# A change to a kernel

A Trainium2 kernel in raw Bass. Each change is traced through the code before it is run; then its result is given, and at the end why.

## The inputs

From the reference program:

~~~python
D_MODEL = 1024
BATCH = 1
SEQ = 256
DEPTH = 1
DEC_BATCH = 8
DEC_SEQ = 1
PAST_LEN = 1024
PAGE_SIZE = 128
CONV_WIDTH = D_MODEL // 4
CONV_K = 3
ATTN_HEAD_DIM = 64
ATTN_HEADS = (D_MODEL - CONV_WIDTH) // ATTN_HEAD_DIM
ATTN_WIDTH = ATTN_HEADS * ATTN_HEAD_DIM
D_MIX = CONV_WIDTH + ATTN_WIDTH
D_IN_PROJ = 3 * CONV_WIDTH + 3 * ATTN_WIDTH
DILATED_PATTERNS = ((128, 1), (512, 4), (2048, 16))
WINDOW_MAX = max(w for w, _ in DILATED_PATTERNS)
ATTN_SCALE = 1.0 / math.sqrt(ATTN_HEAD_DIM)
N_BUCKETS = 32
MAX_DISTANCE = WINDOW_MAX
MEM_TOKENS = 256
MEM_HEADS = 4
MEM_HEAD_DIM = D_MODEL // MEM_HEADS
MEM_WIDTH = MEM_HEADS * MEM_HEAD_DIM
MEM_SCALE = 1.0 / math.sqrt(MEM_HEAD_DIM)
N_EXPERTS = 32
TOP_K = 4
D_FF = D_MODEL
SWIGLU_LIMIT = 7.0
SWIGLU_ALPHA = 1.702
EXPERT_BLOCK = 128
LN_EPS = 1e-5
DEEPNORM_ALPHA = (2 * DEPTH) ** 0.25
DEEPNORM_BETA = (8 * DEPTH) ** -0.25
NEG_INF = -1e30
kernel_name = 'hymba_conv_dilated_attn_moe_decoder_step'
~~~

The reference program's inputs, by name, type and shape:

~~~text
x_prompt: float32 [1, 256, 1024]
x_sample: float32 [8, 1, 1024]
mem_prompt: float32 [1, 256, 1024]
cache_win_k: float32 [1, 8, 1024, 12, 64]
cache_win_v: float32 [1, 8, 1024, 12, 64]
state_conv: float32 [1, 8, 2, 256]
cache_mem_k: float32 [1, 8, 256, 4, 256]
cache_mem_v: float32 [1, 8, 256, 4, 256]
rel_bias_table: float32 [32, 12]
w_in: float32 [1, 1024, 3072]
w_conv: float32 [1, 3, 256]
w_out: float32 [1, 1024, 1024]
ln1_g: float32 [1, 1024]
ln1_b: float32 [1, 1024]
w_mem_q: float32 [1, 1024, 1024]
w_mem_k: float32 [1, 1024, 1024]
w_mem_v: float32 [1, 1024, 1024]
w_mem_o: float32 [1, 1024, 1024]
ln2_g: float32 [1, 1024]
ln2_b: float32 [1, 1024]
w_router: float32 [1, 1024, 32]
b_router: float32 [1, 32]
w_gate_up: float32 [1, 32, 1024, 2048]
b_gate_up: float32 [1, 32, 2048]
w_down: float32 [1, 32, 1024, 1024]
b_down: float32 [1, 32, 1024]
ln3_g: float32 [1, 1024]
ln3_b: float32 [1, 1024]
~~~

## The kernel

This version passes the check below. Parts that the changes do not touch are left out, as marked.

~~~python
import math
from contextlib import ExitStack
import numpy as np
import concourse.bass as bass
from concourse import mybir
F32 = mybir.dt.float32
BF16 = mybir.dt.bfloat16
I32 = mybir.dt.int32
ALU = mybir.AluOpType
ACT = mybir.ActivationFunctionType
AX = mybir.AxisListType
P = 128
D = 1024
DC = D // P
NP_ = 256
NS = 8
T = NP_ + NS
TCH = [(0, P), (P, P), (2 * P, NS)]
CW = 256
H = 12
E = 64
AW = H * E
HP = H // 2
NPROJ = 3 * CW + 3 * AW
MH = 4
MT = 256
NX = 32
TOPK = 4
SLOTS = 64
EPS = 1e-5
ALPHA = 2 ** 0.25
PAST = 1024
PATTERNS = ((128, 1), (512, 4), (2048, 16))
NEG = -1e30
RING = 12
ROWB = (4, 6, 0)
BY_DVE = 5
BY_ACT = (5, 6)
GB0, GC0, HH0, Q0, K0, V0 = 0, 2, 4, 6, 12, 18
def reach(d):
    return sum(1 for w, s in PATTERNS if 0 <= d <= w and d % s == 0)
def bucket(d):
    half = 16
    if d < half:
        return d
    f = np.log(np.float32(d) / np.float32(half)) / np.float32(math.log(2048 / half)) * np.float32(half)
    return min(half + int(f), 31)
def sample_positions():
    pos = [p for p in range(PAST) if reach(PAST - p)]
    return pos
def constants():
# ... lines 52 to 54 left out
    parts["iota"] = np.tile(np.arange(1, SLOTS + 1), (P, 2))
# ... lines 56 to 59 left out
    def column(d):
        c = np.zeros(P)
        c[bucket(max(d, 0))] = 1
        c[32] = math.log(reach(d)) if reach(d) else NEG
        return c
# ... lines 65 to 67 left out
    parts["limit"] = np.tile(np.arange(1, 5) * SLOTS, (P, 1))
# ... lines 69 to 73 left out
CONST, CONST_AT = constants()
NCONST = CONST.shape[1]
def stream():
    s = [("xp", 0), ("mp", 0)] + [("win", i) for i in range(12)]
    for i in range(4):
        s += [("qb", i), ("wk", 2 * i), ("wk", 2 * i + 1), ("wmv", i)]
    s += [("wmk", i) for i in range(4)] + [("wv", b) for b in range(NS)]
    s += [("wout", i) for i in range(4)] + [("wmq", i) for i in range(4)]
    for i in range(4):
        s += [("mqb", i), ("mk", 2 * i), ("mk", 2 * i + 1)]
    s += [("mv", b) for b in range(NS)] + [("wmo", i) for i in range(4)]
    return s
STREAM = stream()
AT = {key: n for n, key in enumerate(STREAM)}
NPRE = len(STREAM)
FILL = {1: 0, 2: 1, 4: 2, 5: 3, 7: 4, 8: 5, 10: 6, 11: 7}
PER_EXPERT = 12
def decoder_layer(nc, x_prompt, x_sample, mem_prompt, cache_win_k, cache_win_v, state_conv, cache_mem_k,
                  cache_mem_v, rel_bias_table, w_in, w_conv, w_out, ln1_g, ln1_b, w_mem_q, w_mem_k, w_mem_v,
                  w_mem_o, ln2_g, ln2_b, w_router, b_router, w_gate_up, b_gate_up, w_down, b_down, ln3_g,
                  ln3_b, const, y_prompt, y_sample, o_wk, o_wv, o_conv, o_mk, o_mv, o_sk, o_sv, o_sconv):
    ctx = ExitStack()
    with ctx:
        def sem(name):
            return ctx.enter_context(nc.semaphore(name))
        ring = ctx.enter_context(nc.sbuf_tensor("ring", [P, RING, 2048], F32))
        ARENA = 28600
        arena = ctx.enter_context(nc.sbuf_tensor("arena", [P, ARENA], F32))
        nswi = ctx.enter_context(nc.sbuf_tensor("nswi", [1, 1], I32))
        ps = ctx.enter_context(nc.psum_tensor("ps", [P, 8, 512], F32))
        psf = ps[:, :, :].rearrange("p b n -> p (b n)")
        scratch_bias = nc.dram_tensor("scratch_bias", [H, P, 384], F32, kind="Internal").ap()
        scratch_q = nc.dram_tensor("scratch_q", [NS, AW], F32, kind="Internal").ap()
        scratch_mq = nc.dram_tensor("scratch_mq", [NS, D], F32, kind="Internal").ap()
        scratch_self = nc.dram_tensor("scratch_self", [NS, H], F32, kind="Internal").ap()
        top = [0]
        def region(n):
            a = top[0]
            top[0] += n
            assert top[0] <= ARENA, top[0]
            return a
        def view(a, *dims):
            n = int(np.prod(dims))
            v = arena[:, a:a + n]
            if len(dims) == 2:
                return v.rearrange("p (a b) -> p a b", a=dims[0])
            if len(dims) == 3:
                return v.rearrange("p (a b c) -> p a b c", a=dims[0], b=dims[1])
            return v
        a_const = region(NCONST)
        cst = view(a_const, NCONST)
        def con(name):
            a, n = CONST_AT[name]
            return cst[:, a:a + n]
# ... lines 128 to 131 left out
        def tiny(n):
            a = cut[0]
            cut[0] += n
            assert cut[0] <= 700
            return small[:, a:a + n]
# ... lines 137 to 193 left out
        xTe = view(m0, DC, P)
# ... lines 195 to 212 left out
        cmax, over, lim4 = view(m2 + 798 + T, 1), view(m2 + 799 + T, 1), view(m2 + 800 + T, 4)
        g3 = view(m2 + 804 + T, 2, D)
        assert m2 + 804 + T + 2 * D <= a_bias + D
        extra = [view(a, 2048) for a in (a_memT, a_memv, a_lg, a_bias + D)]
        yo = view(a_memT, 3, D)
        landed = [sem(f"landed{s}") for s in range(RING)]
        landed_extra = [sem(f"landed_extra{i}") for i in range(4)]
# ... lines 220 to 289 left out
        s_nsw = sem("s_nsw")
# ... lines 291 to 315 left out
        def loads(n):
            return {"wk": 3, "wv": 3, "qb": 0, "mqb": 0}.get(STREAM[n][0], 1)
        def landed_at(n):
            return 16 * sum(loads(m) for m in range(n % RING, n + 1, RING))
        LBASE = [16 * sum(loads(m) for m in range(s, NPRE, RING)) for s in range(RING)]
        def arrived(eng, key):
            n = AT[key]
            if key[0] in ("qb", "mqb"):
                if key[0] == "qb":
                    eng.wait_ge(s_spread, 16 * (key[1] + 1))
                else:
                    eng.wait_ge(s_mq[key[1]], 16)
                return
            eng.wait_ge(landed[n % RING], landed_at(n))
        def slot(key):
            return ring[:, AT[key] % RING, :]
        def quarters(key):
            return slot(key).rearrange("p (k n) -> p k n", k=4)
        def halves(key):
            return slot(key).rearrange("p (k n) -> p k n", k=2)
        DENSE = ["win"] * 6 + ["wmv"] * 2 + ["wmk"] * 2 + ["wout"] * 2 + ["wmq"] * 2 + ["wmo"] * 2
        GROUP0 = {w: DENSE.index(w) for w in ("win", "wmv", "wmk", "wout", "wmq", "wmo")}
        TILE0 = {"win": 0, "wmv": 24, "wmk": 28, "wout": 32, "wmq": 40, "wmo": 48}
        def reader_done(eng, n):
            what, i = STREAM[n]
            if what == "xp":
                eng.wait_ge(s_xT, DC)
            elif what == "mp":
                eng.wait_ge(s_mT, DC)
            elif what in GROUP0:
                if i % 2 == 0:
                    eng.wait_ge(s_half, GROUP0[what] + i // 2 + 1)
                else:
                    per = 2 if what in ("wmv", "wmk") else 4
                    eng.wait_ge(s_dn, TILE0[what] + per * (i // 2 + 1))
            elif what == "qb":
                eng.wait_ge(s_kq, 2 * i + 2)
            elif what == "wk":
                eng.wait_ge(s_kr, i + 1)
            elif what == "mqb":
                if 2 * i < BY_DVE:
                    eng.wait_ge(s_kr2, min(2 * i + 2, BY_DVE))
                if 2 * i + 1 >= BY_DVE:
                    eng.wait_ge(s_kq, NS + 2 * i + 2 - BY_DVE)
            elif what == "mk":
                if i in BY_ACT:
                    eng.wait_ge(s_ka, BY_ACT.index(i) + 1)
                else:
                    eng.wait_ge(s_kr2, min(i, BY_DVE) + 1)
            else:
                eng.wait_ge(s_sav, i // 4 + 1 + (2 if what == "mv" else 0))
        def expert_slot(a, i):
            if i < 4 and a == 0:
                return extra[i]
            return ring[:, (NPRE + (i - 4 if i >= 4 else 8 + i)) % RING, :]
        def expert_landed(a, i):
            if i < 4 and a == 0:
                return landed_extra[i]
            return landed[(NPRE + (i - 4 if i >= 4 else 8 + i)) % RING]
        def item_arrived(eng, it, a, i):
            s = (NPRE + (i - 4 if i >= 4 else 8 + i)) % RING
            if i >= 4:
                eng.wait_ge(landed[s], 32 * it + (16 * a + 16 + LBASE[s]))
            elif a == 1:
                eng.wait_ge(landed[s], 16 * it + (16 + LBASE[s]))
            else:
                eng.wait_ge(landed_extra[i], 16 * it + 16)
        gate_rows = w_gate_up[0]
        down_rows = w_down[0]
        pos = sample_positions()
        assert pos == list(range(0, 512, 16)) + list(range(512, 896, 4)) + list(range(896, PAST))
        block = ctx.enter_context(nc.Block())
        @block.sync
        def _(sp):
            sp.dma_start(ring[:, 0, :].rearrange("p (k n) -> p k n", k=2),
                         x_prompt[0].rearrange("(k p) n -> p k n", p=P)).then_inc(landed[0], 16)
            sp.dma_start(cst, const).then_inc(s_const, 16)
            sp.dma_start(xh[0:NS, 2, :], x_sample.rearrange("b s d -> (b s) d")).then_inc(s_const, 16)
            sp.dma_start(tab[0:NX, :], rel_bias_table).then_inc(s_const, 16)
            sp.dma_start(xh[0:2 * NS, 0, 0:CW], state_conv[0].rearrange("b k c -> (b k) c")).then_inc(s_const, 16)
            for n, (what, i) in enumerate(STREAM):
# ... lines 397 to 402 left out
                if what == "mp":
                    sp.dma_start(two, mem_prompt[0].rearrange("(k p) n -> p k n", p=P)).then_inc(done, 16)
                elif what in GROUP0:
                    w = {"win": w_in, "wmk": w_mem_k, "wmv": w_mem_v, "wout": w_out, "wmq": w_mem_q,
                         "wmo": w_mem_o}[what][0]
                    r0, c0 = 512 * (i % 2), 512 * (i // 2)
                    sp.dma_start(ring[:, n % RING, :].rearrange("p (k n) -> p k n", k=4),
                                 w[r0:r0 + 512, c0:c0 + 512].rearrange("(k p) n -> p k n", p=P)).then_inc(done, 16)
                elif what in ("wk", "wv"):
                    c = (cache_win_k if what == "wk" else cache_win_v)[0, i].rearrange("s h e -> s (h e)")
                    sp.dma_start(two[0:32, 0, 0:AW],
                                 c[0:512].rearrange("(s r) n -> s r n", r=16)[:, 0, :]).then_inc(done, 16)
                    sp.dma_start(two[32:P, 0, 0:AW],
                                 c[512:896].rearrange("(s r) n -> s r n", r=4)[:, 0, :]).then_inc(done, 16)
                    sp.dma_start(two[:, 1, 0:AW], c[896:PAST]).then_inc(done, 16)
                else:
                    c = (cache_mem_k if what == "mk" else cache_mem_v)[0, i].rearrange("m h e -> m (h e)")
                    sp.dma_start(two, c.rearrange("(k p) n -> p k n", p=P)).then_inc(done, 16)
            def expert_load(e, a, i):
                dst, done = expert_slot(a, i), expert_landed(a, i)
                if i < 8:
                    src = gate_rows[bass.ds(e, 1), i * P:(i + 1) * P, :].rearrange("a p n -> (a p) n")
                    sp.dma_start(dst, src).then_inc(done, 16)
                else:
                    src = down_rows[bass.ds(e, 1), (i - 8) * 2 * P:(i - 7) * 2 * P, :].rearrange(
                        "a (k p) n -> p (a k) n", p=P)
                    sp.dma_start(dst.rearrange("p (k n) -> p k n", k=2), src).then_inc(done, 16)
            def item_read(k, i):
                if i < 7:
                    sp.wait_ge(e_wu, 7 * k + (i + 1))
                elif i == 7:
                    sp.wait_ge(e_gu, k + 1)
                elif i < 11:
                    sp.wait_ge(e_du, 3 * k + (i - 7))
                else:
                    sp.wait_ge(e_dn, k + 1)
            def pair_loads(e, it):
                for a in range(2):
                    for i in range(PER_EXPERT):
                        item_read(2 * it + a if i < 4 else 2 * it + (a + 1), i)
                        expert_load(e + a, a, i)
            sp.wait_ge(s_sc, H + MH)
            expert_load(0, 0, 0)
            sp.wait_ge(s_av, H + MH)
            sp.wait_ge(s_mst, 32)
            expert_load(0, 0, 1)
            expert_load(0, 0, 2)
            sp.wait_ge(s_sat, 4)
            expert_load(0, 0, 3)
            for i in range(PER_EXPERT):
                reader_done(sp, NPRE + i - RING)
                expert_load(i // 8, i // 8, (i + 4) % PER_EXPERT)
            for i in range(4, PER_EXPERT):
                item_read(0, i)
                expert_load(1, 1, i)
            with sp.Fori(1, NX // 2) as it:
                pair_loads(it * 2, it - 1)
            sp.wait_ge(s_nsw, 1)
            pairs = sp.value_load(nswi[0:1, 0:1], min_val=16, max_val=80)
            with sp.If(pairs > NX // 2):
                with sp.Fori(NX // 2, pairs) as it:
                    pair_loads((it % 16) * 2, it - 1)
            yp = y_prompt[0].rearrange("(k p) n -> p k n", p=P)
            for t in range(3):
                sp.wait_ge(s_yo, t + 1)
                if t < 2:
                    sp.dma_start(yp[:, t, :], yo[:, t, :]).then_inc(s_yst, 16)
                else:
# ... lines 471 to 476 left out
        def _(pool):
            nc.gpsimd.memset(tab[NX:NX + 1, :], 1.0).then_inc(s_zero, 1)
            pool.wait_ge(s_zero, 1)
            nc.gpsimd.memset(bgu, 0.0).then_inc(s_zero, 1)
            pool.wait_ge(s_const, 64)
            pool.wait_ge(s_zero, 2)
            nc.gpsimd.tensor_copy(tab8[0:NX + 1, :].rearrange("p (b h) -> p b h", b=NS),
                                  tab[0:NX + 1, :].unsqueeze(1).broadcast_to((NX + 1, NS, H))).then_inc(s_zero, 1)
            pool.dma_start(bgu[0:NX, :], b_gate_up[0]).then_inc(s_par, 16)
            with nc.allow_non_contiguous_dma(reason="columns of small parameters"):
                for k in range(3):
                    pool.dma_start(wc[:, k, :], w_conv[0, k].rearrange("(c p) -> p c", p=P)).then_inc(s_par, 16)
                for g, b, gc, bc in ((ln1_g, ln1_b, gcol[0], bcol[0]), (ln2_g, ln2_b, gcol[1], bcol[1])):
                    pool.dma_start(gc, g[0].rearrange("(c p) -> p c", p=P)).then_inc(s_par, 16)
                    pool.dma_start(bc, b[0].rearrange("(c p) -> p c", p=P)).then_inc(s_par, 16)
                pool.dma_start(brc[0:NX, :], b_router[0].rearrange("(e a) -> e a", a=1)).then_inc(s_par, 16)
            pool.dma_start(o_sconv[0, :, 0, :], state_conv[0, :, 1, :]).then_inc(s_stored, 16)
            pool.wait_ge(s_bt_out, 1)
            pool.dma_start(scratch_bias, lg[0:H, 0, 0:384].unsqueeze(1).broadcast_to((H, P, 384))).then_inc(s_bscr, 16)
            pool.wait_ge(s_bscr, 16)
            pool.dma_start(bias, bass.AP(scratch_bias.tensor, P - 1, [[383, P], [P * 384, H], [1, 256]])).then_inc(
                s_bias, 16)
            def spread(kind, src, width, i, done):
                n = AT[(kind, i)]
                reader_done(pool, n - RING)
                dst = ring[:, n % RING, 0:2 * width].rearrange("p (b n) -> p b n", b=2)
                pool.dma_start(dst, src[2 * i:2 * i + 2].unsqueeze(0).broadcast_to((P, 2, width))).then_inc(
                    done, 16)
            def products(kq, kk, width, b):
                arrived(pool, (kq, b // 2))
                arrived(pool, (kk, b))
                q = slot((kq, b // 2))[:, (b % 2) * width:(b % 2 + 1) * width]
                k = halves((kk, b))[:, :, 0:width]
                nc.gpsimd.tensor_tensor(k, k, q.unsqueeze(1).broadcast_to((P, 2, width)), ALU.mult).then_inc(
                    s_kq, 1)
# ... lines 512 to 556 left out
        def _(act):
# ... lines 558 to 560 left out
            def dense_out(n, dst, width, scale=1.0):
                act.wait_ge(s_dn, n + 1)
                nc.scalar.activation(dst, ps[:, n % 4, 0:width], ACT.Copy, scale=scale).then_inc(s_dn_out, 1)
            for n in range(24):
                dense_out(n, proj[:, n, :], T, 0.125 if Q0 <= n < K0 else 1.0)
            def expo(h, wide_):
                act.wait_ge(s_nm, h + 1)
                b = h % 2
                parts = ((0, 256), (256, 512)) if wide_ else ((0, 128), (128, 384))
                for c, (a, z) in enumerate(parts):
                    src = ps[:, 4 + b, a:z] if wide_ else lg[:, b, a:z]
                    nc.scalar.activation(lg[:, b, a:z], src, ACT.Exp, bias=nm[:, b, c:c + 1],
                                         accum_out=sm[:, b, c:c + 1]).then_inc(s_ex, 1)
            def pt_out(h, n):
                act.wait_ge(s_pt, h + 1)
                if h >= 2:
                    act.wait_ge(s_av, h - 1)
                nc.scalar.copy(pt[:, h % 2, 0:n], ps[:, 6, 0:n]).then_inc(s_pt_out, 1)
            def av_out(h):
                act.wait_ge(s_av, h + 1)
                r = E * (h % 2)
                nc.scalar.copy(mixT[r:r + E, 2 + h // 2, 0:NP_], ps[r:r + E, 7, 0:NP_]).then_inc(s_av_out, 1)
# ... lines 583 to 596 left out
            def sample_exp(k, n, own_score):
                act.wait_ge(s_snm, k + 1)
                nc.scalar.activation(es[0:n, 0:256], ps[0:n, 4, 0:256], ACT.Exp, bias=ssm[0:n, 2:3],
                                     accum_out=ssm[0:n, 3:4]).then_inc(s_sex, 1)
                if own_score:
                    nc.scalar.activation(es[0:n, 256:257], ssm[0:n, 0:1], ACT.Exp,
                                         bias=ssm[0:n, 2:3]).then_inc(s_sex, 1)
            def sample_av_out(k, width):
                for g in range(2):
                    act.wait_ge(s_sav, 2 * k + g + 1)
                    nc.scalar.copy(avs[:, g, 0:width], psf[:, 2048 + 1024 * g:2048 + 1024 * g + width]).then_inc(
                        s_sav_out, 1)
            def layer_norm(k):
                for t, (_, n) in enumerate(TCH):
                    act.wait_ge(s_var, 3 * k + t + 1)
                    nc.scalar.activation(rstd[0:n, t, 0:1], rstd[0:n, t, 0:1], ACT.Sqrt).then_inc(s_sq, 1)
                    if k < 2:
                        act.wait_ge(s_mr, 3 * k + t + 1)
                        nc.scalar.activation(xh[0:n, t, :], psf[0:n, 512 * ROWB[t]:512 * ROWB[t] + D], ACT.Identity,
                                             bias=mv[0:n, t, 1:2], scale=rstd[0:n, t, 1:2]).then_inc(s_xh, 1)
                if k == 2:
                    return
                for c in range(0, DC, 2):
                    act.wait_ge(s_lt, DC * k + c + 1)
                    nc.scalar.activation(xT[:, c, :], ps[:, c % 4, 0:T], ACT.Identity, bias=bcol[k][:, c:c + 1],
                                         scale=gcol[k][:, c:c + 1]).then_inc(s_lt_out, 1)
            def key_sum(b):
                act.wait_ge(s_kq, NS + b - BY_DVE + 1)
                for c in range(2):
                    for h in range(MH):
                        v = halves(("mk", b))[:, c, MT * h:MT * h + MT]
                        to = (c * NS + b) * MH + h
                        ins = nc.scalar.activation(v, v, ACT.Copy, accum_out=ssc[:, to:to + 1])
                ins.then_inc(s_ka, 1)
            sample_exp(0, NS * H, True)
            sample_av_out(0, AW)
            act.wait_ge(s_par, 16 * 9)
            act.wait_ge(s_mst, 32)
            layer_norm(0)
            for n in range(40, 48):
                dense_out(n, mqT[:, n - 40, :], T, 1.0 / 16)
            for h in range(H, H + MH + 2):
# ... lines 639 to 642 left out
                if h >= H + 2:
                    act.wait_ge(s_av, h - 1)
                    j = h - 2 - H
                    nc.scalar.copy(mixT[:, 2 * j:2 * j + 2, 0:NP_],
# ... lines 647 to 653 left out
            for t, (_, n) in enumerate(TCH):
                act.wait_ge(s_x2, t + 1)
                b = (4, 6, 2)[t]
                nc.scalar.copy(xh[0:n, t, :], psf[0:n, 512 * b:512 * b + D]).then_inc(s_x2_out, 1)
            act.wait_ge(s_rt_out, 3)
            nc.scalar.activation(rex, rex, ACT.Exp).then_inc(s_gex, 1)
            act.wait_ge(s_nsw, 1)
            act.sem_inc(e_yb, 1)
            act.sem_inc(e_at_out, 1)
            pairs = act.value_load(nswi[0:1, 0:1], min_val=16, max_val=80)
            act.wait_ge(e_gx, 1)
            nc.scalar.copy(xTe, ps[:, 6:8, :].rearrange("p b (c n) -> p (b c) n", n=P)).then_inc(e_gx_out, 1)
            with act.Fori(0, pairs) as it:
                for a in range(2):
                    act.wait_ge(e_g2, 2 * it + (a + 1))
                    nc.scalar.activation(sg_, g2, ACT.Sigmoid, scale=1.702).then_inc(e_sig, 1)
                    if a == 1:
                        act.wait_ge(e_gx, it + 2)
                        nc.scalar.copy(xTe, ps[:, 6:8, :].rearrange("p b (c n) -> p (b c) n", n=P)).then_inc(
                            e_gx_out, 1)
                    act.wait_ge(e_at, 2 * it + (a + 2))
                    nc.scalar.copy(actT, ps[:, 2, :].rearrange("p (q n) -> p q n", q=4)).then_inc(e_at_out, 1)
                act.wait_ge(e_dn, 2 * it + 2)
                nc.scalar.copy(yb, ps[:, 4:6, :]).then_inc(e_yb, 1)
            layer_norm(2)
        @block.vector
        def _(dve):
            own = [0]
            def link(ins):
                own[0] += 1
                ins.then_inc(dve_own, 1)
                dve.wait_ge(dve_own, own[0])
            dve.wait_ge(s_const, 64)
            for c in range(DC):
                dve.wait_ge(s_mT, c + 1)
                nc.vector.tensor_copy(memT[:, c, :], ps[:, 4 + c % 4, 0:MT]).then_inc(s_mT_out, 1)
            nc.vector.tensor_copy(beforeb, con("before")).then_inc(s_low, 1)
            nc.vector.tensor_copy(onesb, con("ones")).then_inc(s_low, 1)
            dve.wait_ge(s_bt, 1)
# ... lines 693 to 714 left out
            def rows_out(k, dst, n, width):
                b = (4, 4, 6, 4, 6, 4, 6)[k] if k < 7 else 4
                dve.wait_ge(s_nat, k + 1)
                nc.vector.tensor_copy(dst, psf[0:n, 512 * b:512 * b + width]).then_inc(s_nat_out, 1)
# ... lines 719 to 744 left out
            def head_norm(h, parts):
                b = h % 2
                dve.wait_ge(s_ex, 2 * h + 2)
                link(nc.vector.reciprocal(rs[:, b, :], sm[:, b, :]))
                for c, (a, z) in enumerate(parts):
                    ins = nc.vector.tensor_scalar(lg[:, b, a:z], lg[:, b, a:z], rs[:, b, c:c + 1], None, ALU.mult)
                    ins.then_inc(s_pn, 1)
            def key_sums(kk, width, heads, b, n_products, done):
                dve.wait_ge(s_kq, n_products)
                n = width // heads
                src = halves((kk, b))[:, :, 0:width].rearrange("p c (h e) -> p c h e", e=n)
                dst = ssc[:, 0:2 * NS * heads].rearrange("p (c b h) -> p c b h", c=2, b=NS)[:, :, b, :]
                nc.vector.tensor_reduce(dst, src, AX.X, ALU.add).then_inc(done, 1)
            def key_scores(b):
                arrived(dve, ("mqb", b // 2))
                arrived(dve, ("mk", b))
                for c in range(2):
                    for h in range(MH):
                        k = halves(("mk", b))[:, c, MT * h:MT * h + MT]
                        q = slot(("mqb", b // 2))[:, (b % 2) * D + MT * h:(b % 2) * D + MT * h + MT]
                        to = (c * NS + b) * MH + h
                        ins = nc.vector.tensor_tensor_reduce(k, k, q, 1.0, 0.0, ALU.mult, ALU.add,
                                                             ssc[:, to:to + 1])
                ins.then_inc(s_kr2, 1)
# ... lines 769 to 818 left out
            def residual(n0):
                for n in range(n0, n0 + DC):
                    dve.wait_ge(s_dn, n + 1)
                    x = xT[:, n - n0, :]
                    nc.vector.scalar_tensor_tensor(x, x, ALPHA, ps[:, n % 4, 0:T], ALU.mult, ALU.add).then_inc(
                        s_dn_out, 1)
            def layer_norm(k):
                def rows(t):
                    return psf[0:TCH[t][1], 512 * ROWB[t]:512 * ROWB[t] + D]
                def stats_of(t):
                    n = TCH[t][1]
                    dve.wait_ge(s_ln, 3 * k + t + 1)
                    for j in range(2):
                        own[0] += 1
                        nc.vector.bn_stats(stats[0:n, t, 6 * j:6 * j + 6], ps[0:n, ROWB[t] + j, :]).then_inc(
                            dve_own, 1)
                    dve.wait_ge(dve_own, own[0])
                    link(nc.vector.bn_aggr(mv[0:n, t, :], stats[0:n, t, :]))
                    nc.vector.tensor_scalar(rstd[0:n, t, 0:1], mv[0:n, t, 1:2], EPS, None, ALU.add).then_inc(s_var, 1)
                def scale_of(t):
                    n = TCH[t][1]
                    dve.wait_ge(s_sq, 3 * k + t + 1)
                    link(nc.vector.reciprocal(rstd[0:n, t, 1:2], rstd[0:n, t, 0:1]))
                    if k < 2:
                        nc.vector.scalar_tensor_tensor(mv[0:n, t, 1:2], mv[0:n, t, 0:1], -1.0, rstd[0:n, t, 1:2],
                                                       ALU.mult, ALU.mult).then_inc(s_mr, 1)
                def centred(t):
                    n = TCH[t][1]
                    nc.vector.scalar_tensor_tensor(yo[0:n, t, :], rows(t), mv[0:n, t, 0:1], g3[0:n, 0, :],
                                                   ALU.subtract, ALU.mult).then_inc(s_g3d, 1)
                def finished(t):
                    n = TCH[t][1]
                    dve.wait_ge(s_g3d, t + 1)
                    nc.vector.scalar_tensor_tensor(yo[0:n, t, :], yo[0:n, t, :], rstd[0:n, t, 1:2], g3[0:n, 1, :],
                                                   ALU.mult, ALU.add).then_inc(s_yo, 1)
# ... lines 854 to 881 left out
            def mem_head_max(h):
                b = h % 2
                dve.wait_ge(s_sc, h + 1)
                link(nc.vector.tensor_reduce(mx[:, b, :], ps[:, 4 + b, :].rearrange("p (c m) -> p c m", c=2), AX.X,
                                             ALU.max))
                dve.wait_ge(s_pt, h - 1)
                nc.vector.tensor_scalar(nm[:, b, :], mx[:, b, :], -1.0, None, ALU.mult).then_inc(s_nm, 1)
# ... lines 889 to 918 left out
            nc.vector.tensor_copy(lgt[:, 0:2, :], ps[:, 1, 0:2 * NX].rearrange("p (t e) -> p t e", t=2)).then_inc(
                dve_own, 1)
            nc.vector.tensor_copy(lgt[0:NS, 2, :], ps[0:NS, 1, 2 * NX:3 * NX]).then_inc(dve_own, 1)
            dve.wait_ge(dve_own, own[0])
            for t in range(3):
# ... lines 924 to 932 left out
            for t in range(3):
                own[0] += 1
                nc.vector.tensor_tensor_scan(cum[:, t, :], con("ones")[:, 0:NX], eqm[:, t, :], left[:, t:t + 1],
                                             ALU.mult, ALU.add).then_inc(dve_own, 1)
            dve.wait_ge(dve_own, own[0])
            link(nc.vector.scalar_tensor_tensor(cum, cum, float(TOPK), eqm, ALU.is_le, ALU.mult))
            nc.vector.tensor_tensor(msk, cum, gtm, ALU.add).then_inc(s_rt_out, 1)
            nc.vector.tensor_tensor(rex, lgt, wide(top8[:, :, 0:1]), ALU.subtract).then_inc(s_rt_out, 1)
            dve.wait_ge(s_rt_out, 2)
            dve.wait_ge(s_rt, 3)
            own[0] += 2
            nc.vector.scalar_tensor_tensor(posm[:, 0:2, :], ps[:, 1, 128:192].rearrange("p (t e) -> p t e", t=2),
                                           1.0, msk[:, 0:2, :], ALU.add, ALU.mult).then_inc(dve_own, 1)
            nc.vector.scalar_tensor_tensor(posm[0:NS, 2:3, :], ps[0:NS, 1, 192:224].unsqueeze(1), 1.0,
                                           msk[0:NS, 2:3, :], ALU.add, ALU.mult).then_inc(dve_own, 1)
            dve.wait_ge(dve_own, own[0])
            four = (P, 3, 2, SLOTS)
            iota4 = con("iota").rearrange("p (a s) -> p a s", a=2).unsqueeze(1).broadcast_to(four)
            def select(q):
                nc.vector.tensor_tensor(Sel, iota4, posm[:, :, bass.ds(q, 2)].unsqueeze(3).broadcast_to(four),
                                        ALU.is_equal).then_inc(e_sel, 1)
            def pick_biases(q):
                nc.vector.tensor_copy(selE, ident[:, bass.ds(q, 2)].unsqueeze(2).broadcast_to((P, 2, SLOTS))
                                      ).then_inc(e_sb, 1)
            def advance(q, n):
                dve.wait_ge(e_sel, n)
                nc.vector.tensor_tensor(SelG, Sel, gat[:, :, bass.ds(q, 2)].unsqueeze(3).broadcast_to(four),
                                        ALU.mult).then_inc(e_selg, 1)
                nc.vector.tensor_scalar(posm[:, :, bass.ds(q, 2)], posm[:, :, bass.ds(q, 2)], -float(SLOTS), None,
                                        ALU.add).then_inc(e_pos, 1)
            select(0)
            link(nc.vector.tensor_reduce(cmax[0:1, :], ps[0:1, 1, 224:256], AX.X, ALU.max))
            link(nc.vector.tensor_scalar(lim4[0:1, :], con("limit")[0:1, :], cmax[0:1, :], None, ALU.is_lt))
            link(nc.vector.tensor_reduce(over[0:1, :], lim4[0:1, :], AX.X, ALU.add))
            nc.vector.tensor_scalar(nswi[0:1, 0:1], over[0:1, :], 16.0, 16.0, ALU.mult, ALU.add).then_inc(s_nsw, 1)
            pick_biases(0)
            dve.wait_ge(s_gex, 1)
            link(nc.vector.tensor_tensor(rex, rex, msk, ALU.mult))
            link(nc.vector.tensor_reduce(rsum, rex, AX.X, ALU.add))
            link(nc.vector.reciprocal(rsum, rsum))
            nc.vector.tensor_tensor(gat, rex, wide(rsum.unsqueeze(2)), ALU.mult).then_inc(s_rt_out, 1)
            dve.wait_ge(s_rt_out, 4)
# ... lines 975 to 978 left out
            for half in range(2):
                nc.vector.tensor_copy(SelT[0:NX, half, :], ps[0:NX, 3, 0:T]).then_inc(s_rt_out, 1)
            def clamp(k):
                dve.wait_ge(e_gu, k + 1)
                nc.vector.tensor_scalar(g2, ps[:, 0, :], 7.0, None, ALU.min).then_inc(e_g2, 1)
                dve.wait_ge(e_act, k + 1)
                nc.vector.tensor_scalar(u2, ps[:, 1, :], 7.0, -7.0, ALU.min, ALU.max).then_inc(e_u2, 1)
            def swiglu(k):
                dve.wait_ge(e_u2, k + 2)
                nc.vector.scalar_tensor_tensor(u2, u2, 1.0, g2, ALU.add, ALU.mult).then_inc(e_mul, 1)
                dve.wait_ge(e_mul, k + 1)
                dve.wait_ge(e_sig, k + 1)
                dve.wait_ge(e_at, k + 1)
                nc.vector.tensor_tensor(act_, u2, sg_, ALU.mult).then_inc(e_act, 1)
            def add_scattered(n):
                dve.wait_ge(e_y_out, DC * n + 1)
                for c in range(DC):
                    dve.wait_ge(e_y, DC * n + (c + 1))
                    nc.vector.tensor_tensor(xT[:, c, :], xT[:, c, :], ps[:, 2 + c % 2, 0:T], ALU.add).then_inc(
                        e_y_out, 1)
            dve.wait_ge(s_alpha, 1)
# ... lines 1000 to 1023 left out
        def _(pe):
# ... lines 1025 to 1071 left out
            def columns(x):
                return [(lambda n: ps[:, n % 4, 0:T],
                         lambda w, k, kk, j=j: w[:, k, P * j:P * j + P],
                         lambda w, k, kk: x[:, kk, :]) for j in range(4)]
            def token_rows(x):
                return [(lambda n: ps[:, n % 4, :],
                         lambda w, k, kk, m=m: x[:, kk, P * m:P * m + P],
                         lambda w, k, kk: w[:, k, :]) for m in range(2)]
# ... lines 1080 to 1082 left out
            def turn(k, src, col, n, chunks):
                b = (4, 4, 6, 4, 6, 4, 6)[k] if k < 7 else 4
                if k in (3, 4, 5, 6):
                    pe.wait_ge(s_nat_out, k - 1)
                for c in range(chunks):
                    ins = tp(psf[0:n, 512 * b + P * c:512 * b + P * c + P], src[:, c, col:col + n], ident)
                ins.then_inc(s_nat, 1)
# ... lines 1090 to 1098 left out
            def scores(h):
                r, c, b = E * (h % 2), h // 2, 4 + h % 2
                if h >= 2:
                    pe.wait_ge(s_nm, h - 1)
                q = proj[r:r + E, Q0 + c, :]
                k = proj[r:r + E, K0 + c, :]
                mm(ps[:, b, 0:P], q[:, 0:P], k[:, 0:P], start=True, stop=True)
                mm(ps[:, b, P:3 * P], q[:, P:2 * P], k[:, 0:2 * P], start=True, stop=True).then_inc(s_sc, 1)
            def probs_turned(h):
                pe.wait_ge(s_pn, 2 * h + 2)
                if h >= 1:
                    pe.wait_ge(s_pt_out, h)
                for j in range(3):
                    ins = tp(ps[:, 6, P * j:P * j + P], lg[:, h % 2, P * j:P * j + P], ident)
                ins.then_inc(s_pt, 1)
            def values(h):
                pe.wait_ge(s_pt_out, h + 1)
                if h >= 1:
                    pe.wait_ge(s_av_out, h)
                r = E * (h % 2)
                v = vnat[:, :, E * h:E * h + E]
                mm(ps[r:r + E, 7, 0:P], v[:, 0, :], pt[:, h % 2, 0:P], start=True, stop=True)
                mm(ps[r:r + E, 7, P:NP_], v[:, 0, :], pt[:, h % 2, P:NP_], start=True, stop=False)
                mm(ps[r:r + E, 7, P:NP_], v[:, 1, :], pt[:, h % 2, NP_:NP_ + P], start=False,
                   stop=True).then_inc(s_av, 1)
# ... lines 1124 to 1253 left out
            def x2_rows(t):
                (t0, n), b = TCH[t], (4, 6, 2)[t]
                for c in range(DC):
                    ins = tp(psf[0:n, 512 * b + P * c:512 * b + P * c + P], xT[:, c, t0:t0 + n], ident)
                ins.then_inc(s_x2, 1)
# ... lines 1259 to 1276 left out
            def gather():
                for c in range(DC):
                    for t, (_, n) in enumerate(TCH):
                        ins = mm(ps[:, 6 + c // 4, P * (c % 4):P * (c % 4) + P], xh[0:n, t, P * c:P * c + P],
                                 Sel[0:n, t].rearrange("p a s -> p (a s)"), start=(t == 0), stop=(t == 2))
                ins.then_inc(e_gx, 1)
            pe.wait_ge(s_x2_out, 3)
            pe.wait_ge(e_sel, 1)
            gather()
            pe.wait_ge(s_rt_out, 4)
            for t, (t0, n) in enumerate(TCH):
                ins = tp(ps[0:NX, 3, t0:t0 + n], gat[0:n, t, :], ident[0:n, 0:n])
            ins.then_inc(s_rt, 1)
            pe.wait_ge(s_nsw, 1)
            def gate_up(it, a):
                first = True
                for c in range(-1, 8):
                    if c >= 0:
                        item_arrived(pe, it, a, c)
                        w, x = expert_slot(a, c), xTe[:, c, SLOTS * a:SLOTS * a + SLOTS]
                    else:
                        w, x = bgu, selE[:, a, :]
                    for gu in range(2):
                        for j in range(2):
                            ins = mm(ps[64 * j:64 * j + 64, gu, :], x,
                                     w[:, D * gu + 512 * j:D * gu + 512 * j + 512], start=(c < 0), stop=(c == 7),
                                     skip_group_check=True)
                    if 0 <= c < 7:
                        ins.then_inc(e_wu, 1)
                ins.then_inc(e_gu, 1)
            def turn_act(it, a):
                for q in range(4):
                    ins = tp(ps[:, 2, P * q:P * q + P], act_[:, P * q:P * q + P], ident)
                ins.then_inc(e_at, 1)
            def down(it, a):
                for i in range(4):
                    item_arrived(pe, it, a, 8 + i)
                    w = expert_slot(a, 8 + i).rearrange("p (k n) -> p k n", k=2)
                    for kk in range(2):
                        m = 2 * i + kk
                        x = actT[:, m % 4, 64 * (m // 4):64 * (m // 4) + 64]
                        for j in range(2):
                            half = j if a == 0 else 1 - j
                            ins = mm(ps[64 * j:64 * j + 64, 4 + half, :], x, w[:, kk, 512 * half:512 * half + 512],
                                     start=(m == 0), stop=(m == 7), skip_group_check=True)
                    ins.then_inc(e_du if i < 3 else e_dn, 1)
            def scatter():
                for c in range(DC):
                    half = c // 4
                    if c >= 2:
                        pe.wait_ge(e_y_out, scattered[0] + c)
                    mm(ps[:, 2 + c % 2, 0:T], yb[:, half, P * (c % 4):P * (c % 4) + P], SelT[:, half, :],
                       start=True, stop=True).then_inc(e_y, 1)
            scattered = [0]
            pe.sem_inc(e_at, 1)
            pairs = pe.value_load(nswi[0:1, 0:1], min_val=16, max_val=80)
            pe.wait_ge(s_par, 16 * 9)
            with pe.Fori(0, pairs) as it:
                scattered[0] = DC * it
                pe.wait_ge(e_gx_out, it + 1)
                pe.wait_ge(e_sb, it + 1)
                pe.wait_ge(e_u2, 2 * it + 1)
                gate_up(it, 0)
                pe.wait_ge(s_first, 16)
                pe.wait_ge(s_rt_out, 6)
                pe.wait_ge(s_alpha, 1)
                pe.wait_ge(e_yb, it + 1)
                pe.wait_ge(e_st_out, 3 * it + 1)
                pe.wait_ge(e_at_out, 2 * it + 1)
                scatter()
                pe.wait_ge(e_y_out, DC * it + (DC + 1))
                pe.wait_ge(e_selg, it + 1)
                for t, (t0, n) in enumerate(TCH):
                    ins = tp(ps[:, 3, t0:t0 + n], SelG[0:n, t].rearrange("p a s -> p (a s)"), ident[0:n, 0:n])
                ins.then_inc(e_st, 1)
                pe.wait_ge(e_act, 2 * it + 2)
                turn_act(it, 0)
                pe.wait_ge(e_at_out, 2 * it + 2)
                down(it, 0)
                pe.wait_ge(e_u2, 2 * it + 2)
                gate_up(it, 1)
                pe.wait_ge(e_sel, it + 2)
                gather()
                pe.wait_ge(e_act, 2 * it + 3)
                turn_act(it, 1)
                pe.wait_ge(e_at_out, 2 * it + 3)
                down(it, 1)
            scattered[0] = DC * pairs
            pe.wait_ge(e_yb, pairs + 1)
            pe.wait_ge(e_st_out, 3 * pairs + 1)
            scatter()
            pe.wait_ge(e_y_out, DC * pairs + (DC + 1))
            layer_norm(2)
_INS = ["x_prompt", "x_sample", "mem_prompt", "cache_win_k", "cache_win_v", "state_conv", "cache_mem_k",
# ... lines 1371 to 1373 left out
_OUTS = [(1, NP_, D), (NS, 1, D), (1, 1, NP_, H, E), (1, 1, NP_, H, E), (1, 1, 2, CW), (1, 1, MT, MH, D // MH),
         (1, 1, MT, MH, D // MH), (1, NS, 1, H, E), (1, NS, 1, H, E), (1, NS, 2, CW)]
def kernel(**inputs):
# ... lines 1377 to 1382 left out
    for name in _INS:
        a = _np.ascontiguousarray(inputs[name])
        arrays[f"in_{name}_dram"] = a
        args.append(nc.dram_tensor(f"in_{name}_dram", a.shape, _mybir.dt.from_np(a.dtype), kind="ExternalInput").ap())
    arrays["shape_constants"] = CONST
    args.append(nc.dram_tensor("shape_constants", CONST.shape, _mybir.dt.float32, kind="ExternalInput").ap())
    for i, shape in enumerate(_OUTS):
        args.append(nc.dram_tensor(f"out_{i}_dram", shape, _mybir.dt.float32, kind="ExternalOutput").ap())
# ... lines 1391 to 1394 left out
~~~

## The check

Each version is built for the chip and then run in the instruction-level simulator with its race detector on. The run must end, and the outputs must be finite and agree with the reference within bounds. A version can fail by a data race, a semaphore race, a deadlock, NaN or inf, wrong values, a read of memory that it has not written, or a refusal by the build. The simulator fills memory that was never written with NaN and refuses most reads of bytes that still belong to an earlier tile.

## Change 1, to the kernel above

~~~diff
--- before.py
+++ after.py
@@ -88,6 +88,8 @@
 NPRE = len(STREAM)
 FILL = {1: 0, 2: 1, 4: 2, 5: 3, 7: 4, 8: 5, 10: 6, 11: 7}
 PER_EXPERT = 12
+ESLOTS = 16
+ROUND = 4 * PER_EXPERT
 def decoder_layer(nc, x_prompt, x_sample, mem_prompt, cache_win_k, cache_win_v, state_conv, cache_mem_k,
                   cache_mem_v, rel_bias_table, w_in, w_conv, w_out, ln1_g, ln1_b, w_mem_q, w_mem_k, w_mem_v,
                   w_mem_o, ln2_g, ln2_b, w_router, b_router, w_gate_up, b_gate_up, w_down, b_down, ln3_g,
@@ -99,7 +101,7 @@
         ring = ctx.enter_context(nc.sbuf_tensor("ring", [P, RING, 2048], F32))
         ARENA = 28600
         arena = ctx.enter_context(nc.sbuf_tensor("arena", [P, ARENA], F32))
-        nswi = ctx.enter_context(nc.sbuf_tensor("nswi", [1, 1], I32))
+        nswi = ctx.enter_context(nc.sbuf_tensor("nswi", [1, 2], I32))
         ps = ctx.enter_context(nc.psum_tensor("ps", [P, 8, 512], F32))
         psf = ps[:, :, :].rearrange("p b n -> p (b n)")
         scratch_bias = nc.dram_tensor("scratch_bias", [H, P, 384], F32, kind="Internal").ap()
@@ -364,22 +366,15 @@
                     eng.wait_ge(s_kr2, min(i, BY_DVE) + 1)
             else:
                 eng.wait_ge(s_sav, i // 4 + 1 + (2 if what == "mv" else 0))
-        def expert_slot(a, i):
-            if i < 4 and a == 0:
-                return extra[i]
-            return ring[:, (NPRE + (i - 4 if i >= 4 else 8 + i)) % RING, :]
-        def expert_landed(a, i):
-            if i < 4 and a == 0:
-                return landed_extra[i]
-            return landed[(NPRE + (i - 4 if i >= 4 else 8 + i)) % RING]
-        def item_arrived(eng, it, a, i):
-            s = (NPRE + (i - 4 if i >= 4 else 8 + i)) % RING
-            if i >= 4:
-                eng.wait_ge(landed[s], 32 * it + (16 * a + 16 + LBASE[s]))
-            elif a == 1:
-                eng.wait_ge(landed[s], 16 * it + (16 + LBASE[s]))
-            else:
-                eng.wait_ge(landed_extra[i], 16 * it + 16)
+        def expert_slot(m):
+            m %= ESLOTS
+            return extra[m] if m < 4 else ring[:, (NPRE + m - 4) % RING, :]
+        def expert_landed(m):
+            m %= ESLOTS
+            return landed_extra[m] if m < 4 else landed[(NPRE + m - 4) % RING]
+        def item_arrived(eng, r, m):
+            base = 0 if m % ESLOTS < 4 else LBASE[(NPRE + m % ESLOTS - 4) % RING]
+            eng.wait_ge(expert_landed(m), 48 * r + (16 * (m // ESLOTS) + 16 + base))
         gate_rows = w_gate_up[0]
         down_rows = w_down[0]
         pos = sample_positions()
@@ -418,8 +413,9 @@
                 else:
                     c = (cache_mem_k if what == "mk" else cache_mem_v)[0, i].rearrange("m h e -> m (h e)")
                     sp.dma_start(two, c.rearrange("(k p) n -> p k n", p=P)).then_inc(done, 16)
-            def expert_load(e, a, i):
-                dst, done = expert_slot(a, i), expert_landed(a, i)
+            def item_load(e0, m):
+                e, i = e0 + m // PER_EXPERT, m % PER_EXPERT
+                dst, done = expert_slot(m), expert_landed(m)
                 if i < 8:
                     src = gate_rows[bass.ds(e, 1), i * P:(i + 1) * P, :].rearrange("a p n -> (a p) n")
                     sp.dma_start(dst, src).then_inc(done, 16)
@@ -427,7 +423,8 @@
                     src = down_rows[bass.ds(e, 1), (i - 8) * 2 * P:(i - 7) * 2 * P, :].rearrange(
                         "a (k p) n -> p (a k) n", p=P)
                     sp.dma_start(dst.rearrange("p (k n) -> p k n", k=2), src).then_inc(done, 16)
-            def item_read(k, i):
+            def item_read(k0, m):
+                k, i = k0 + m // PER_EXPERT, m % PER_EXPERT
                 if i < 7:
                     sp.wait_ge(e_wu, 7 * k + (i + 1))
                 elif i == 7:
@@ -436,32 +433,34 @@
                     sp.wait_ge(e_du, 3 * k + (i - 7))
                 else:
                     sp.wait_ge(e_dn, k + 1)
-            def pair_loads(e, it):
-                for a in range(2):
-                    for i in range(PER_EXPERT):
-                        item_read(2 * it + a if i < 4 else 2 * it + (a + 1), i)
-                        expert_load(e + a, a, i)
+            def round_loads(e0, before):
+                for m in range(ROUND):
+                    if m < ESLOTS:
+                        item_read(before, m + ROUND - ESLOTS)
+                    else:
+                        item_read(before + 4, m - ESLOTS)
+                    item_load(e0, m)
             sp.wait_ge(s_sc, H + MH)
-            expert_load(0, 0, 0)
+            item_load(0, 0)
             sp.wait_ge(s_av, H + MH)
             sp.wait_ge(s_mst, 32)
-            expert_load(0, 0, 1)
-            expert_load(0, 0, 2)
+            item_load(0, 1)
+            item_load(0, 2)
             sp.wait_ge(s_sat, 4)
-            expert_load(0, 0, 3)
-            for i in range(PER_EXPERT):
+            item_load(0, 3)
+            for i in range(RING):
                 reader_done(sp, NPRE + i - RING)
-                expert_load(i // 8, i // 8, (i + 4) % PER_EXPERT)
-            for i in range(4, PER_EXPERT):
-                item_read(0, i)
-                expert_load(1, 1, i)
-            with sp.Fori(1, NX // 2) as it:
-                pair_loads(it * 2, it - 1)
-            sp.wait_ge(s_nsw, 1)
-            pairs = sp.value_load(nswi[0:1, 0:1], min_val=16, max_val=80)
-            with sp.If(pairs > NX // 2):
-                with sp.Fori(NX // 2, pairs) as it:
-                    pair_loads((it % 16) * 2, it - 1)
+                item_load(0, 4 + i)
+            for m in range(ESLOTS, ROUND):
+                item_read(0, m - ESLOTS)
+                item_load(0, m)
+            with sp.Fori(1, NX // 4) as r:
+                round_loads(r * 4, (r - 1) * 4)
+            sp.wait_ge(s_nsw, 2)
+            rounds = sp.value_load(nswi[0:1, 1:2], min_val=8, max_val=40)
+            with sp.If(rounds > NX // 4):
+                with sp.Fori(NX // 4, rounds) as r:
+                    round_loads((r % 8) * 4, (r - 1) * 4)
             yp = y_prompt[0].rearrange("(k p) n -> p k n", p=P)
             for t in range(3):
                 sp.wait_ge(s_yo, t + 1)
@@ -657,7 +656,7 @@
                 nc.scalar.copy(xh[0:n, t, :], psf[0:n, 512 * b:512 * b + D]).then_inc(s_x2_out, 1)
             act.wait_ge(s_rt_out, 3)
             nc.scalar.activation(rex, rex, ACT.Exp).then_inc(s_gex, 1)
-            act.wait_ge(s_nsw, 1)
+            act.wait_ge(s_nsw, 2)
             act.sem_inc(e_yb, 1)
             act.sem_inc(e_at_out, 1)
             pairs = act.value_load(nswi[0:1, 0:1], min_val=16, max_val=80)
@@ -965,6 +964,7 @@
             link(nc.vector.tensor_scalar(lim4[0:1, :], con("limit")[0:1, :], cmax[0:1, :], None, ALU.is_lt))
             link(nc.vector.tensor_reduce(over[0:1, :], lim4[0:1, :], AX.X, ALU.add))
             nc.vector.tensor_scalar(nswi[0:1, 0:1], over[0:1, :], 16.0, 16.0, ALU.mult, ALU.add).then_inc(s_nsw, 1)
+            nc.vector.tensor_scalar(nswi[0:1, 1:2], over[0:1, :], 8.0, 8.0, ALU.mult, ALU.add).then_inc(s_nsw, 1)
             pick_biases(0)
             dve.wait_ge(s_gex, 1)
             link(nc.vector.tensor_tensor(rex, rex, msk, ALU.mult))
@@ -1287,13 +1287,13 @@
             for t, (t0, n) in enumerate(TCH):
                 ins = tp(ps[0:NX, 3, t0:t0 + n], gat[0:n, t, :], ident[0:n, 0:n])
             ins.then_inc(s_rt, 1)
-            pe.wait_ge(s_nsw, 1)
-            def gate_up(it, a):
-                first = True
+            pe.wait_ge(s_nsw, 2)
+            def gate_up(r, k):
+                a = k % 2
                 for c in range(-1, 8):
                     if c >= 0:
-                        item_arrived(pe, it, a, c)
-                        w, x = expert_slot(a, c), xTe[:, c, SLOTS * a:SLOTS * a + SLOTS]
+                        item_arrived(pe, r, PER_EXPERT * k + c)
+                        w, x = expert_slot(PER_EXPERT * k + c), xTe[:, c, SLOTS * a:SLOTS * a + SLOTS]
                     else:
                         w, x = bgu, selE[:, a, :]
                     for gu in range(2):
@@ -1304,19 +1304,19 @@
                     if 0 <= c < 7:
                         ins.then_inc(e_wu, 1)
                 ins.then_inc(e_gu, 1)
-            def turn_act(it, a):
+            def turn_act():
                 for q in range(4):
                     ins = tp(ps[:, 2, P * q:P * q + P], act_[:, P * q:P * q + P], ident)
                 ins.then_inc(e_at, 1)
-            def down(it, a):
+            def down(r, k):
                 for i in range(4):
-                    item_arrived(pe, it, a, 8 + i)
-                    w = expert_slot(a, 8 + i).rearrange("p (k n) -> p k n", k=2)
+                    item_arrived(pe, r, PER_EXPERT * k + 8 + i)
+                    w = expert_slot(PER_EXPERT * k + 8 + i).rearrange("p (k n) -> p k n", k=2)
                     for kk in range(2):
                         m = 2 * i + kk
                         x = actT[:, m % 4, 64 * (m // 4):64 * (m // 4) + 64]
                         for j in range(2):
-                            half = j if a == 0 else 1 - j
+                            half = j if k % 2 == 0 else 1 - j
                             ins = mm(ps[64 * j:64 * j + 64, 4 + half, :], x, w[:, kk, 512 * half:512 * half + 512],
                                      start=(m == 0), stop=(m == 7), skip_group_check=True)
                     ins.then_inc(e_du if i < 3 else e_dn, 1)
@@ -1329,14 +1329,15 @@
                        start=True, stop=True).then_inc(e_y, 1)
             scattered = [0]
             pe.sem_inc(e_at, 1)
-            pairs = pe.value_load(nswi[0:1, 0:1], min_val=16, max_val=80)
+            rounds = pe.value_load(nswi[0:1, 1:2], min_val=8, max_val=40)
             pe.wait_ge(s_par, 16 * 9)
-            with pe.Fori(0, pairs) as it:
+            def pair(r, n):
+                it = 2 * r + n
                 scattered[0] = DC * it
                 pe.wait_ge(e_gx_out, it + 1)
                 pe.wait_ge(e_sb, it + 1)
                 pe.wait_ge(e_u2, 2 * it + 1)
-                gate_up(it, 0)
+                gate_up(r, 2 * n)
                 pe.wait_ge(s_first, 16)
                 pe.wait_ge(s_rt_out, 6)
                 pe.wait_ge(s_alpha, 1)
@@ -1350,17 +1351,21 @@
                     ins = tp(ps[:, 3, t0:t0 + n], SelG[0:n, t].rearrange("p a s -> p (a s)"), ident[0:n, 0:n])
                 ins.then_inc(e_st, 1)
                 pe.wait_ge(e_act, 2 * it + 2)
-                turn_act(it, 0)
+                turn_act()
                 pe.wait_ge(e_at_out, 2 * it + 2)
-                down(it, 0)
+                down(r, 2 * n)
                 pe.wait_ge(e_u2, 2 * it + 2)
-                gate_up(it, 1)
+                gate_up(r, 2 * n + 1)
                 pe.wait_ge(e_sel, it + 2)
                 gather()
                 pe.wait_ge(e_act, 2 * it + 3)
-                turn_act(it, 1)
+                turn_act()
                 pe.wait_ge(e_at_out, 2 * it + 3)
-                down(it, 1)
+                down(r, 2 * n + 1)
+            with pe.Fori(0, rounds) as r:
+                for n in range(2):
+                    pair(r, n)
+            pairs = 2 * rounds
             scattered[0] = DC * pairs
             pe.wait_ge(e_yb, pairs + 1)
             pe.wait_ge(e_st_out, 3 * pairs + 1)
~~~

### Trace

1. The diff, in order.
 - `ESLOTS = 16` and `ROUND = 48` are new.
 - `nswi` grows to `[1, 2]`.
 - `expert_slot`, `expert_landed` and `item_arrived` are indexed by item `m` in a round of four experts: `extra[0..3]`, twelve ring slots, and the semaphores `landed_extra` and `landed`.
 - `item_load`, `item_read` and `round_loads` replace the pair versions on the sync queue, with new start-up and loops.
 - The scalar engine waits `s_nsw` 2.
 - The vector engine adds a write of `nswi[0:1, 1:2]` with a second `s_nsw` increment.
 - On the tensor engine `gate_up` and `down` get new arguments, `turn_act` loses its arguments, and the loop runs `rounds` times over two pairs.

2. Slot mapping. The stream length is 2+12+16+4+8+4+4+12+8+4 = 74, so NPRE is 74 and NPRE % 12 is 2. Items 0..3 go to `extra[0..3]`; items 4..15 go to ring slots (74+m-4)%12 = 2..11, 0, 1. Item 16 returns to `extra[0]`, item 20 to ring slot 2, item 47 to ring slot 1. Since 48 = 3·16, every slot gets exactly three loads a round and item 0 of the next round lands in `extra[0]` again. The writer and the reader use the same function of m.

3. Start-up. Items 0..3 keep their old gates `s_sc`, `s_av`, `s_mst`, `s_sat`. Then `reader_done(sp, NPRE + i - RING)` precedes `item_load(0, 4 + i)`: for i=0 the reader is that of stream item 62, slot 2, and item 4 is in slot 2. For i=11 it is stream item 73, slot 1, and item 15 is in slot 1. The old code placed expert 1's first four items in (74+8+i)%12; item 12 now gives (74+8)%12, the same. The first sixteen loads are unchanged.

4. Do the landed thresholds count correctly? `48 * r + (16 * (m // ESLOTS) + 16 + base)`. For item 0, r=0: 16 on `landed_extra[0]`. Item 16: 32. Item 32: 48. Round 1 item 0: 64, the fourth load. For item 20: `LBASE[2]` + 32, the second expert load in slot 2. Middle r=4, item 47: 192+32+16+base = base+240, load number 15. Last r=7, item 47: 336+48 = base+384, load 24, and 8 rounds times 3 is 24. They agree.

5. Can two loads be in flight on one semaphore, a hazard the Trainium skill (DMA: Bandwidth & Descriptors) names for shared completion semaphores? Load m+16 is issued only after `item_read` of m, and PE reads m only after its full count. At most one load per slot is in flight, so each wait is met by one load only.

6. Reuse gates. First round m=16 waits `item_read(0, 0)`: `e_wu` ≥ 1, posted by the last of four matmuls on item 0. m=23 waits item 7: `e_gu` ≥ 1. m=24..26 wait items 8..10: `e_du` ≥ 1..3. m=27 waits `e_dn` ≥ 1. m=47 waits item 31, expert 2, i=7: `e_gu` ≥ 3. In a later round with before=4(r-1): m=0 waits m+32=32, expert before+2, i=8, `e_du` ≥ 3(before+2)+1; at r=1 that is 7, the first down item of expert 2, which did occupy `extra[0]`. m=15 waits item 47, `e_dn` ≥ before+4. m=16 waits `item_read(before + 4, 0)`, this round's expert 0. All name the true prior occupant. The Trainium skill (TensorE: Matmul & The Clock Gate) states that matmuls complete in program order, so the last matmul's increment covers the earlier ones.

7. Could the deeper reuse of `extra` deadlock? The sync queue loads m in order, and needs only m-16 consumed; PE consumes m in order: gate items 0..7, down 8..11, next expert. When PE wants m, loads up to m need reads up to m-16, all behind PE. The gate on the first reuse moved from `e_wu` ≥ 5 to ≥ 1, an earlier point. No cycle is formed.

8. Trip counts. `over` is 0..4; `nswi[0]` = 16+16·over and `nswi[1]` = 8+8·over, so `pairs = 2 * rounds` matches scalar's count: 16 and 8, up to 80 and 40, inside the declared ranges. `Fori(1, 8)` loads experts 4..31, last 28+3. The overflow loop uses `(r % 8) * 4` with before=(r-1)*4; at r=8 the expert is 0 and before is 28, the last ordinary round.

9. `nswi[0:1, 1:2]`: who writes it before the reads? The vector line, after `over` was produced under `link`. SP and PE wait `s_nsw` 2 before their loads, scalar also. Column 0 is a different word. Any vector read of `nswi` is in left-out lines; the first increment still follows the first write on that engine. Space: 98304+114400+8 = 212712 bytes of about 212992; four more bytes fit.

10. PE body. `it = 2 * r + n` gives 0,1,2,3,…,15. At r=7, n=1: `e_u2` ≥ 31 then 32, `e_sel` ≥ 17, `scattered[0]` = 120, as before for it=15. Parity `k % 2` reproduces a for `xTe`, `selE` and the `half` swap. Nested expressions such as 2·(2r+n)+1 have a precedent: the old `7 * k` with k = 2·(it-1)+a. The removed `first` was unused. After the loop, `DC * pairs`, `pairs + 1` and `3 * pairs + 1` keep their values.

11. `yo` overlays `a_memT` for 3·1024 words. `extra[0]` is last read by item 32, now a down item of expert 2, and the other extras by items 33..35. Vector writes `yo` in `layer_norm(2)` after `s_ln`, which PE posts after its loop and last scatter. Do stray loads remain? The loads equal 48 times rounds, each awaited by PE, so none is outstanding. `g3` ends at or below `a_bias + D`, where `extra[3]` begins.

12. Down items may now sit in `extra`: `view(a, 2048)` is a two-dimensional view, so its `rearrange` with k=2 gives [128, 2, 1024] for both the DMA and the matmul.

13. Weighing. The riskiest access is the reload of a slot with the next item sixteen later, closed by `item_read(before, m + ROUND - ESLOTS)` and `item_read(before + 4, m - ESLOTS)`. What remains is builder capacity for the doubled loop bodies, which nothing printed shows to be short. A pass is forecast.

Verdict before the run: it passes the check (chance of passing: 88 in 100).

### Result

The version deadlocked.

~~~text
DeadlockException: Deadlock detected!
simulate(): machine quiescent with 24 timeline(s) still parked — deadlock:
  Core 0: PE waits for SP, SP waits for PE.
  The program has branches, so an instruction said to be still to come may never run.
  Core 0: PE is stuck at I-3774 (Matmult, kernel.py:1320): landed6 (Sem106) is 96 and must be >= 288. SP I-258 (DMACopy, kernel.py:421) would add 16, but SP is stuck at it; 7 more instructions would add to it.
  Core 0: SP is stuck at I-258 (DMACopy, kernel.py:421): e_du (Sem207) is 0 and must be >= 1. PE I-3777 (Matmult, kernel.py:1320) would add 1, but comes 3 instructions after I-3774, where PE is stuck; 11 more instructions woul
~~~

## Trying a fix

No step of the trace found this; step 10 took the arguments of `pair` as constant. PE waits in `down` for `landed6` ≥ 288 but has 96. Item 8 uses slot 6 with `LBASE[6]` = 80, so round 0 needs 96, which has arrived. Inside `pair(r, n)`, `for t, (t0, n) in enumerate(TCH)` rebinds the argument `n` to `NS` = 8. Then `down(r, 2 * n)` asks for k = 16 and m = 200: 200 % 16 is 8, the same slot, but 200 // 16 is 12, giving 192 + 16 + 80 = 288. SP is held at item 24 by `e_du` ≥ 1. The new argument `n` set this off. The later `gate_up` and `down` with `2 * n + 1` suffer equally. A repair must keep `n` through the body; renaming the loop's variable cures all three calls. No other printed loop in `pair` rebinds it.

~~~diff
--- before.py
+++ after.py
@@ -1348,6 +1348,7 @@
                 pe.wait_ge(e_y_out, DC * it + (DC + 1))
                 pe.wait_ge(e_selg, it + 1)
-                for t, (t0, n) in enumerate(TCH):
-                    ins = tp(ps[:, 3, t0:t0 + n], SelG[0:n, t].rearrange("p a s -> p (a s)"), ident[0:n, 0:n])
+                for t, (t0, rows) in enumerate(TCH):
+                    ins = tp(ps[:, 3, t0:t0 + rows], SelG[0:rows, t].rearrange("p a s -> p (a s)"),
+                             ident[0:rows, 0:rows])
                 ins.then_inc(e_st, 1)
                 pe.wait_ge(e_act, 2 * it + 2)
~~~

With `n` kept at 0 or 1, k runs 0..3 in a round, so item 8 waits for 96 and item 47 names its third load. The transposes keep their shapes, and `rows` hides nothing that `pair` uses. No space or semaphore count changes. The remaining risk is a fault behind the first down projection, such as the overflow loop or the later reuse of `extra`, which the deadlock kept from running. The recounted gates and thresholds agree, so a pass is likely. Chance of passing: 90 in 100.

The patched version passed the check.

The pass confirms that keeping `n` intact lets every wait be met, and it bears out the slot and gate counts on the path that was run; the patched version was not run on a chip. It does not show whether the overflow loops over `rounds` were entered. The patch cures the fault, adds no wait and gives up no part of the change. Renaming the parameter of `pair` and its uses would serve equally.

## Why change 1 failed

The code decides the case: Python binds one name `n` per function, and a `for` target in a body rebinds a parameter of that name. In the kernel before the change the same loop rebound `n` harmlessly, because `down(it, 0)`, `gate_up(it, 1)` and `down(it, 1)` took the literals 0 and 1, and nothing printed after the loop reads that `n`. A chip would hang on the same waits.

The trace in hindsight. Step 10 went wrong by what it left out. Its "`it = 2 * r + n` gives 0,1,2,3,…,15" is true, since `it` is computed at the top of `pair`, but the step did not follow `n` past the transpose loop, although that loop is printed in the tensor-engine body of the kernel before the change, and `TCH` ends in `(2 * P, NS)`.

"Parity `k % 2` reproduces a" survives, since 16 and 17 keep the parity of 0 and 1.

Step 4's arithmetic is correct, but was done for the intended items rather than for those passed. Step 7's "PE consumes m in order" and "No cycle is formed" fail, because PE asks for item 200 after item 7. Step 11's claim that every load is awaited by PE fails with it, and so does step 5's "each wait is met by one load only", since the wait for 288 is never met. Step 13's "What remains is builder capacity" is false too: the rebound `n` remained. All of these hold in the patched version. The slot, reuse and trip-count checks in steps 2, 3, 6 and 8 hold in both.

To carry over. When a loop body is turned into a function or gains a loop variable, list every name that the body binds, tuple targets in `for` included, and check that none rebinds a parameter or loop variable whose old value is used later. Then work out the semaphore thresholds with the values that reach the call.
